# A change to a kernel

A Trainium2 kernel in raw Bass. Each change is traced through the code before it is run; then its result is given, and at the end why.

## The inputs

From the reference program:

~~~python
D_MODEL = 1024
BATCH = 1
SEQ = 512
DEPTH = 1
DEC_BATCH = 8
DEC_SEQ = 4
PAST_LEN = 256
PAGE_SIZE = 128
HEAD_DIM = 64
MIX_DIM = D_MODEL
CONV_DIM = MIX_DIM // 2
CONV_K = 3
ATTN_DIM = MIX_DIM - CONV_DIM
N_HEADS = ATTN_DIM // HEAD_DIM
N_KV_HEADS = 2
GROUP = N_HEADS // N_KV_HEADS
KV_DIM = N_KV_HEADS * HEAD_DIM
N_BRANCH = 3
CMP_BLOCK = 32
CMP_STRIDE = 16
CMP_HIDDEN = 256
SLC_BLOCK = 64
N_SEL = 16
WINDOW = 512
Q_BLOCK = 128
FORCE_SCORE = 1e4
NUM_BUCKETS = 32
MAX_DISTANCE = 128
N_GROUPS = 4
EXPERTS_PER_GROUP = 8
N_EXPERTS = N_GROUPS * EXPERTS_PER_GROUP
TOP_K = 2
D_EXPERT = 512
EXPERT_BLOCK = 128
PLE_DIM = 256
EPS = 1e-6
W_IN_COLS = 3 * CONV_DIM + ATTN_DIM + 6 * KV_DIM + N_BRANCH * N_HEADS
kernel_name = 'hymba_conv_nsa_hmoe_step'
~~~

The reference program's inputs, by name, type and shape:

~~~text
x_prompt: float32 [1, 512, 1024]
x_sample: float32 [8, 4, 1024]
p_prompt: float32 [1, 1, 512, 256]
p_sample: float32 [1, 8, 4, 256]
cache_k_cmp: float32 [1, 20, 128, 2, 64]
cache_v_cmp: float32 [1, 20, 128, 2, 64]
cache_k_slc: float32 [1, 20, 128, 2, 64]
cache_v_slc: float32 [1, 20, 128, 2, 64]
cache_k_win: float32 [1, 8, 256, 2, 64]
cache_v_win: float32 [1, 8, 256, 2, 64]
state_conv: float32 [1, 8, 2, 512]
page_table: int32 [8, 2]
w_in: float32 [1, 1024, 2840]
w_out: float32 [1, 1024, 1024]
conv_w: float32 [1, 3, 512]
norm_mix: float32 [1, 1024]
norm_ffn: float32 [1, 1024]
norm_ple: float32 [1, 1024]
q_norm: float32 [1, 64]
k_norm: float32 [1, 3, 64]
cmp_pe_k: float32 [1, 32, 64]
cmp_w1_k: float32 [1, 2048, 256]
cmp_w2_k: float32 [1, 256, 64]
cmp_pe_v: float32 [1, 32, 64]
cmp_w1_v: float32 [1, 2048, 256]
cmp_w2_v: float32 [1, 256, 64]
rel_bias: float32 [32, 8]
w_router_group: float32 [1, 1024, 4]
b_router_group: float32 [1, 4]
w_router_expert: float32 [1, 1024, 32]
b_router_expert: float32 [1, 32]
w_exp_gate: float32 [1, 32, 1024, 512]
w_exp_up: float32 [1, 32, 1024, 512]
w_exp_down: float32 [1, 32, 512, 1024]
w_ple: float32 [1, 256, 1024]
w_ple_gate: float32 [1, 1024, 1024]
b_ple_gate: float32 [1, 1024]
~~~

## The kernel

This version passes the check below. Parts that the changes do not touch are left out, as marked.

~~~python
from contextlib import ExitStack
import numpy as np
import concourse.bass as bass
from concourse import mybir
F32 = mybir.dt.float32
F32R = mybir.dt.float32r
I32 = mybir.dt.int32
ALU = mybir.AluOpType
ACT = mybir.ActivationFunctionType
X = mybir.AxisListType.X
P = 128
D = 1024
DC = D // P
SEQ, NB, NT = 512, 8, 4
NS = NB * NT
N = SEQ + NS
TP = SEQ // P
TT = TP + 1
CONV, HD, NH, NKV = 512, 64, 8, 2
G = NH // NKV
CC = CONV // P
# ... lines 22 to 30 left out
NE, NG, DE = 32, 4, 512
EG = NE // NG
SLOTS = 64
MAXOV = (2 * N - 1) // SLOTS
JOBS = NE + MAXOV + 1
OVMAX = (N - 1) // SLOTS
NOROW = 4096
# ... lines 38 to 43 stand in the diff
KEYS_S = PAST + NT
KC, VC, KS, VS, KW, VW = [i * P for i in range(6)]
C_ID, C_TRI, C_ONE, C_IO, C_DESC, C_EID, C_NM, C_HM, C_SEL, C_JB, C_SL, C_PI, C_END = np.cumsum(
    [0, P, P, P, SLOTS, NE, NE, NH, NKV, 2 * P, JOBS, JOBS, 2]).tolist()
def rows(t):
    return P if t < TP else NS
# ... lines 50 to 89 left out
        self.eng.wait_ge(self.sem, self.n)
SEMS = """
# ... lines 92 to 98 stand in the diff
ss_pT ss_pv ss_soft ss_sum ss_tr st_ok tm_done tm_norm tr_done tr_k tr_q vc_in vcmp_out vec_in w1_in
w2_in wc0 wc1 wc2 wc3 win_in winout wl0a wl0b wl0d wl1a wl1b wl1d wl2a wl2b wl2d wout_in wpg_in
wr_in ws_ok x0_in x1_in x2_in x3_e x3_h x3_in x4_in xT_done xT_ok xT_t x_tr xn_done
"""
def bcast(ap, n):
    return bass.AP(tensor=ap.tensor, offset=ap.offset, ap=[[0, P], [1, n]])
def build(nc, a, o):
    ctx = ExitStack()
    with ctx:
        base, K = 16512, 1024
        def at(name, shape, off, dt=F32):
            return nc.alloc_sbuf_tensor_at(name, shape, dt, offset=base + int(off))
# ... lines 111 to 120 left out
        xT = at("xT", [P, DC, N], 68 * K)
        mixT = at("mixT", [P, DC, N], 86 * K)
# ... lines 123 to 125 left out
        junk = at("junk", [P, D], 104 * K)
# ... lines 127 to 130 left out
        xn = at("xn", [P, 2, D], 131.5 * K)
# ... lines 132 to 135 left out
        RB = 147.5 * K
# ... lines 137 to 141 left out
        vcache = at("vcache", [P, NPG, P], RB + 8 * K)
        kcT = at("kcT", [P, NPG, P], RB + 16 * K)
        vwin = at("vwin", [P, NPG, P], RB + 24 * K)
        samp, sacur = run_of(RB + 32 * K)
        ssc = samp("ssc", [P, 2, PAST + NS])
# ... lines 147 to 154 stand in the diff
        upp = at("upp", [P, SEQ + 2], 12 * K)
        ups = at("ups", [P, NB, 2 + NT], 14.25 * K)
        nsq = at("nsq", [P, P], 137 * K)
        cs_out = at("cs_out", [18, CONV], 188 * K)
        cs_in = at("cs_in", [P, CC, 2 + 2 * NB], 46.25 * K)
# ... lines 160 to 167 left out
        lg = rsmall("lg", [P, TT, NG + NE])
# ... lines 169 to 187 left out
        xe = at("xe", [P, 2, 4, P], 72 * K)
# ... lines 189 to 192 left out
        wpg = at("wpg", [P, DC, D], 0)
# ... lines 194 to 196 left out
        hpT = at("hpT", [P, 2, DC, P], 40 * K)
        sgt = at("sgt", [P, 2, D], 94.25 * K)
        tail, tcur = run_of(142.25 * K)
        plo = tail("plo", [P, TT, D])
        bpg = tail("bpg", [P, D])
        junk2 = tail("junk2", [P, D])
# ... lines 203 to 214 stand in the diff
        ssq = small("ssq", [P, TT])
        rn = small("rn", [P, TT])
        ss12 = small("ss12", [P, 12])
        gates = small("gates", [P, TT, 24])
        w2s = small("w2s", [P, 2, HD])
        eps = small("eps", [P, 1])
        hb = small("hb", [P, 2])
        dbase = scur[0]
# ... lines 223 to 227 left out
        SM = small("SM", [P, KEYS_S])
        cmb = small("cmb", [P, 2, NCH])
# ... lines 230 to 235 stand in the diff
        tok = small("tok", [P, TT], I32)
        osam = small("osam", [P, 2, P])
        kcb, kcp, g24 = osam[:, 0, :], osam[:, 1, :], osam[:, 1, 0:24]
        upst = small("upst", [P, CC, 2 * NB])
# ... lines 240 to 253 left out
        ps = ctx.enter_context(nc.psum_tensor("ps", [P, 8, 512], F32))
        bline = nc.dram_tensor("biaslines", (NH, P, BL), F32).ap()
        hn_d = nc.dram_tensor("hn_rows", (N, D), F32).ap()
        pl_d = nc.dram_tensor("embed_rows", (SEQ, D), F32).ap()
        plq_d = nc.dram_tensor("embed_rows_sample", (P, 256), F32).ap()
        S = {n: ctx.enter_context(nc.semaphore(n)) for n in SEMS.split()}
        block = ctx.enter_context(nc.Block())
        def eye(n):
            return cst[0:n, C_ID:C_ID + n]
        kv_out = list(enumerate(("k_cmp", "v_cmp", "k_slc", "v_slc", "k_win", "v_win")))
        w_in = a["w_in"].rearrange("(p c) n -> p c n", c=DC)
        TM = [(3 * CONV, 512), (3 * CONV + 512, 512), (3 * CONV + 1024, 280)]
# ... lines 266 to 276 left out
        G0, G1, D0, D1, U0, U1 = range(6)
        SOURCE = [(WGU[0], 0), (WGU[0], 1), (WD, 0), (WD, 1), (WGU[1], 0), (WGU[1], 1)]
# ... lines 279 to 282 left out
        def load_piece(sp, slot, i, e):
            src, half = SOURCE[i]
            if isinstance(e, int):
                part = src[e, :, half, :]
            else:
                part = src[bass.ds(e, 1), :, half, :].rearrange("e p n -> p (e n)")
            sp.dma_start(W[slot][:, PLACE[slot][i], :], part).then_inc(S[f"wl{slot}{LANDED[i]}"], 16)
# ... lines 290 to 310 left out
        def overflow(eng, nov, work):
            with eng.If(nov > 0):
# ... lines 313 to 327 stand in the diff
            return 2 * (s % 2)
        def n_steps(i, kind):
# ... lines 330 to 341 left out
        def _(sp):
            def rows_in(t):
                src = a["x_prompt"][t * P:(t + 1) * P, :] if t < TP else a["x_sample"]
                sp.dma_start(h[0:rows(t), t, :], src).then_inc(S[f"x{t}_in"], 16)
            def group_in(g):
                c0, n = TM[g]
                sp.dma_start(group(g), w_in[:, :, c0:c0 + n]).then_inc(S[f"wc{TM_ORDER.index(g)}"], 16)
            def conv_in(c4):
                for j in range(3):
                    sp.dma_start(conv_w(c4)[:, :, j * P:(j + 1) * P],
                                 w_in[:, :, j * CONV + c4 * P:j * CONV + (c4 + 1) * P]).then_inc(S[f"wc{c4}"], 16)
# ... lines 353 to 363 left out
            def prompt_rows(i, nm, done):
                sp.dma_start(o[nm + "_p"].rearrange("(t p) c -> p t c", p=P),
                             kvt[:, 0:TP, i * P:(i + 1) * P]).then_inc(S[done], 16)
            rows_in(0)
            sp.dma_start(cst[:, 0:P], a["consts"][:, 0:P]).then_inc(S["wpg_in"], 16)
            c0, n = TM[1]
            sp.dma_start(group(1)[:, 0:DC // 2, :], w_in[:, 0:DC // 2, c0:c0 + n]).then_inc(S["wc0"], 16)
            rows_in(1)
            sp.dma_start(group(1)[:, DC // 2:DC, :], w_in[:, DC // 2:DC, c0:c0 + n]).then_inc(S["bpg_in"], 16)
# ... lines 373 to 376 left out
            sp.dma_start(pti[:, 0:NPG], bcast(pt, NPG)).then_inc(S["pt_in"], 16)
# ... lines 378 to 405 left out
            sp.wait_ge(S["hid_done"], 2)
# ... lines 407 to 417 left out
            sp.wait_ge(S["hid_done"], 4)
# ... lines 419 to 425 left out
            sp.wait_ge(S["cv_done"], 6)
            conv_in(3)
# ... lines 428 to 441 stand in the diff
            sp.dma_start(br[:, 0:NG], bcast(a["b_router_group"], NG)).then_inc(S["wr_in"], 16)
            sp.dma_start(br[:, NG:NG + NE], bcast(a["b_router_expert"], NE)).then_inc(S["wr_in"], 16)
            sp.wait_ge(S["ot_ok"], TP)
            for i in (G0, G1, U0, U1, D0, D1):
                load_piece(sp, 0, i, 0)
# ... lines 447 to 450 left out
            sp.dma_start(pin[:, 0:TP, :], a["p_prompt"].rearrange("(t p) n -> p t n", p=P)).then_inc(S["ple_in"], 16)
            sp.dma_start(pin[0:NS, TP, :], a["p_sample"]).then_inc(S["ple_in"], 16)
# ... lines 453 to 471 stand in the diff
                sp.wait_ge(S["f_pl"], 4 + t)
                if t < TP:
# ... lines 474 to 480 left out
            def load_gu(J):
                sp.wait_ge(S["gu_done"], 2 * (J - 3) + 1)
                load_piece(sp, J % 3, G0, J)
                load_piece(sp, J % 3, U0, J)
                sp.wait_ge(S["gu_done"], 2 * (J - 3) + 2)
# ... lines 486 to 504 left out
            sp.dma_start(bpg[:], bcast(a["b_ple_gate"], D)).then_inc(S["bpg_in"], 16)
# ... lines 506 to 530 left out
            sp.wait_ge(S["cs_outd"], 16 * 2)
            sp.wait_ge(S["f_out0"], 16 * 6)
# ... lines 533 to 538 stand in the diff
                pool.dma_start(gk0[hh * HD:(hh + 1) * HD, :], a["k_norm"][0, :].rearrange("(p x) -> p x", x=1)).then_inc(S["vec_in"], 16)
                for i in range(2):
                    pool.dma_start(gk[:, i, hh * HD:(hh + 1) * HD], bcast(a["k_norm"][i + 1, :], HD)).then_inc(S["vec_in"], 16)
# ... lines 542 to 544 left out
            pool.dma_start(mixT[0:NBUCK + 1, 0:2, 0:320], a["buckets"].rearrange("b (k n) -> b k n", k=2)).then_inc(S["vec_in"], 16)
            pool.dma_start(mixT[0:2 * NB, 2, 0:512], a["state_conv"]).then_inc(S["vec_in"], 16)
            def chunk_rows(which):
# ... lines 548 to 553 left out
                nc.gpsimd.tensor_copy(X1[:].rearrange("c (g r d) -> c r g d", g=NKV, d=HD),
                                      X1raw[:].rearrange("c (r g d) -> c r g d", g=NKV, d=HD)).then_inc(S["X_pm"], 1)
# ... lines 556 to 567 left out
            pool.wait_ge(S["hn_out"], 16 * TT)
# ... lines 569 to 579 left out
            def gather_job(J):
                pool.wait_ge(S["hadd"], J * NU)
# ... lines 582 to 589 left out
        def _(act):
            A = nc.scalar.activation
            C = ACT.Copy
            act.dma_start(gmix[:], a["norm_mix"].rearrange("(p c) -> p c", c=DC)).then_inc(S["x0_in"], 16)
            sums = []
            def root_of(x, src, n):
                A(x, src, ACT.Sqrt, scale=1.0 / n, bias=eps[0:x.shape[0], 0:1]).then_inc(S["root_ok"], 1)
            def head_roots(r, n):
                sums.append(1)
# ... lines 599 to 604 stand in the diff
                act.wait_ge(S["sq_done"], t + 1)
                root_of(rn[0:rows(t), t:t + 1], ssq[0:rows(t), t:t + 1], D)
# ... lines 607 to 632 left out
            def q_columns(t):
                r = rows(t)
                act.wait_ge(S["tr_done"], t + 1)
                A(qT[:, :, t * P:t * P + r], ps[:, 6, :].rearrange("p (g n) -> p g n", g=G)[:, :, 0:r], C,
                  scale=gq[:, 0:1]).then_inc(S["tr_q"], 1)
# ... lines 638 to 640 left out
            A(blrow[:].rearrange("p (k n) -> p k n", k=2), ps[:, 0:2, 0:320], C).then_inc(S["bl_sb"], 1)
# ... lines 642 to 650 left out
            def hidden(i):
                act.wait_ge(S["hid_b"], i + 1)
                if i:
                    act.wait_ge(S["cb_done"], i)
                for m in range(2):
                    A(hidt[:, m, :], ps[:, 4 + m, 0:2 * XC], ACT.Gelu_apprx_tanh, bias=hb[:, m:m + 1]).then_inc(S["hid_gelu"], 1)
            def conv_xh(c4):
# ... lines 658 to 660 left out
                A(xh[:].rearrange("p (k n) -> p k n", k=2), ps[:, 0:2, 0:N // 2], C).then_inc(S["cv_xh"], 1)
# ... lines 662 to 664 left out
            A(gates[:], gates[:], ACT.Exp, scale=-1.0).then_inc(S["g_exp"], 1)
# ... lines 666 to 671 left out
            def sample_exps(first):
                for u in (first, first + 1):
# ... lines 674 to 677 left out
                    A(spr[:, u % 2, 0:w], ssc[:, u % 2, 0:w], ACT.Exp, bias=st[:, u:u + 1], scale=-1.0,
                      accum_out=st[:, 8 + u:9 + u]).then_inc(S["ss_exp"], 1)
# ... lines 680 to 684 left out
            def x_half(half):
                act.wait_ge(S["x3_h"], half + 1)
                if half == 0:
                    act.wait_ge(S["cv_u"], CC - 1)
                A(xh[:, half * (N // 2):(half + 1) * (N // 2)], ps[:, 7, 0:N // 2], C).then_inc(S["x3_e"], 1)
# ... lines 690 to 701 left out
            def block_exps(i):
                nk = blocks(i)
                act.wait_ge(S["cm_sub"], i + 1)
                A(cme[:, 0:NH * nk], cms[:, 0:NH * nk], ACT.Exp).then_inc(S["cm_exp"], 1)
            def probs_columns(i, kind, j):
# ... lines 707 to 710 left out
                if i < TP - 1:
                    A(pT[0:r, n % 2, :, :], ps[0:r, 4:6, :], C).then_inc(S["b_ca"], 1)
                else:
                    A(pT[0:r, n % 2, 0, :], ps[0:r, 4, :], C).then_inc(S["b_ca"], 1)
# ... lines 715 to 776 left out
            probs_columns(3, 2, 3)
            act.wait_ge(S["kvout"], 16 * 8)
# ... lines 779 to 789 stand in the diff
                A(plT[:, :, t * P:t * P + (n - 1) * P + r].rearrange("p c (t n) -> p t c n", n=r),
                  ps[:, bank, 0:n * 2 * P].rearrange("p (t c n) -> p t c n", c=2, n=P)[:, :, :, 0:r], C).then_inc(S["f_pl"], 1)
            def projected(t):
                b = 2 * ((t + 1) % 2)
                act.wait_ge(S["f_ple"], 4 + t)
                if t >= 2:
                    act.wait_ge(S[f"pl_out{t % 2}"], 16 * (t // 2))
                if t < TP:
# ... lines 798 to 806 stand in the diff
            act.wait_ge(S["r_log"], 1)
            A(tg[:], tg[:], ACT.Exp).then_inc(S["r_exp"], 1)
            projected(0)
            act.wait_ge(S["r_e2"], 1)
            A(rs[:, 5, :], rs[:, 4, :], ACT.Exp).then_inc(S["r_exp"], 1)
# ... lines 812 to 814 left out
            def gated(J):
                b = two(J)
                act.wait_ge(S["gu_done"], J * 2 + 2)
# ... lines 818 to 820 left out
            def high_rows(J):
# ... lines 822 to 826 left out
                for k in range(2):
                    A(yk[two(J)][0:SLOTS, k * 512:(k + 1) * 512], ps[k * SLOTS:(k + 1) * SLOTS, down_bank(J), :], C)\
                        .then_inc(S["hi_ok"], 1)
# ... lines 830 to 839 left out
            def squares(t):
                r = rows(t)
                act.wait_ge(S["hadd"], n * NU + (UNIT_OF[t] - NU))
                A(junk2[0:r, :], h[0:r, t, :], ACT.Square, accum_out=ssq[0:r, t:t + 1]).then_inc(S["sq_done"], 1)
                act.wait_ge(S["sq_done"], 2 * TT + t + 1)
# ... lines 845 to 848 left out
            for n_, (t, c0, w) in enumerate([(t, 0, D) for t in range(TP - 1)] + [(TP - 1, 0, 512), (TP - 1, 512, 512), (TP, 0, 256)]):
                act.wait_ge(S["f_z"], n_ + 1)
                A(sgt[:, t % 2, c0:c0 + w], sgt[:, t % 2, c0:c0 + w], ACT.Sigmoid).then_inc(S["f_sig"], 1)
# ... lines 852 to 855 left out
        def _(pe):
            T = nc.tensor.transpose
            def mm(out, l, r, start, stop, skip=False):
                return nc.tensor.matmul(out, l, r, start=start, stop=stop, skip_group_check=skip)
# ... lines 860 to 868 stand in the diff
                for c in range(DC):
# ... lines 870 to 879 stand in the diff
                if t:
                    pe.wait_ge(S["tr_q"], t)
                    pe.wait_ge(S["tr_k"], t)
                for g in range(G):
                    T(ps[:, 6, g * P:g * P + r], qn[0:r, t % 2, g * P:(g + 1) * P], eye(r))
                T(ps[:, 7, 0:r], kvt[0:r, t, KS:KS + P], eye(r))
                T(ps[:, 7, P:P + r], kvt[0:r, t, KW:KW + P], eye(r)).then_inc(S["tr_done"], 1)
            def token_block(g, t, chunks=range(DC)):
                k = tm(g, t)
                b, w = 4 + (k - 1) % 2, group(g)
                if chunks[0] == 0:
# ... lines 891 to 901 stand in the diff
                        continue
                    for q, n in enumerate((P, P, 24) if g == 2 else (P,) * 4):
                        last = mm(ps[NS * q:NS * (q + 1), b, 0:n], xT[:, c, SEQ:N], w[:, c, P * q:P * q + n],
                                  c == 0, c == DC - 1, True)
# ... lines 906 to 912 stand in the diff
                token_block(1, t, range(DC // 2, DC))
# ... lines 914 to 927 left out
            def chunk_T(i, pp):
# ... lines 929 to 938 left out
                for hh in range(NKV):
                    cols = slice(D * hh + P * pp, D * hh + P * (pp + 1))
# ... lines 941 to 943 left out
            def compress_hidden(i, m):
                if i:
                    pe.wait_ge(S["hid_gelu"], 2)
# ... lines 947 to 958 left out
                last.then_inc(S["hid_done"], 1)
            def compress_out(i):
                pe.wait_ge(S["hid_gelu"], 2 * i + 2)
# ... lines 962 to 973 left out
            def conv(c4, j, half, between=None):
# ... lines 975 to 980 left out
                elif j == 2:
                    pe.wait_ge(S["hid_gelu"], 4)
# ... lines 983 to 1001 left out
            def sample_scores(u):
                rt = u % 2
                bank = 6 + rt
# ... lines 1005 to 1163 left out
            def probs_T(i, kind, j):
# ... lines 1165 to 1171 left out
                for m in range(NH):
                    to = slice((m % G) * P, (m % G + 1) * P)
# ... lines 1174 to 1308 left out
            probs_T(3, 2, 3)
            values(3, 2, 2)
# ... lines 1311 to 1348 stand in the diff
                    v = pin[0:r, t + k, :].rearrange("r (p c) -> r p c", c=2)
                    for c in range(2):
                        last = T(ps[:, bank, (2 * k + c) * P:(2 * k + c) * P + r], v[:, :, c], eye(r))
                last.then_inc(S["f_ple"], 1)
            def project(t, half):
# ... lines 1354 to 1356 left out
                if t == TP:
                    for c in range(2):
                        for q in range(4):
                            last = mm(ps[NS * q:NS * (q + 1), b, 0:256], plT[:, c, SEQ:N], wple[:, c, q * 256:(q + 1) * 256],
                                      c == 0, c == 1, True)
                    last.then_inc(S["f_ple"], 1)
                    return
                for c in range(2):
# ... lines 1365 to 1373 stand in the diff
            pe.wait_ge(S["asn_ok"], 1)
            every = ps[:, 7, 0:TT * NE]
            mm(every, cst[:, C_TRI:C_TRI + P], asn[:].rearrange("p t e -> p (t e)"), True, False)
            mm(every, cst[:, C_ONE:C_ONE + P], cum[:].rearrange("p t e -> p (t e)"), False, True)
            total_ = ps[:, 7, TT * NE:(TT + 1) * NE]
            mm(total_, cst[:, C_ONE:C_ONE + P], cum[:, TP, :], True, False)
            mm(total_, cst[0:NS, C_ONE:C_ONE + P], asn[0:NS, TP, :], False, True).then_inc(S["pf_done"], 1)
# ... lines 1381 to 1401 left out
            def rows_T(J):
                pe.wait_ge(S[f"gath{two(J)}"], gathered(J))
                if not isinstance(J, int):
                    pe.wait_ge(S["hT_ok"], J)
                    pe.sem_inc(S["passed"], 1)
                elif J >= 2:
                    pe.wait_ge(S["hT_ok"], J - 1)
                elif J:
                    pe.wait_ge(S["xT_done"], J)
# ... lines 1411 to 1416 left out
            def gate_up(J, part):
                slot, b = slot_of(J), two(J)
                half = part // 2
                if part == 0:
                    pe.wait_ge(S["xT_done"], J + 1)
# ... lines 1422 to 1432 left out
                if part % 2:
                    last.then_inc(S["gu_done"], 1)
            def hidden_T(J):
                pe.wait_ge(S["hm_ok"], J + 1)
                if not isinstance(J, int):
                    pe.wait_ge(S["xT_done"], J + 1)
                elif J + 1 < NE:
                    pe.wait_ge(S["xT_done"], J + 2)
                else:
                    pe.wait_ge(S["hT_ok"], J)
# ... lines 1443 to 1448 left out
            def down(J, part):
                slot, b = slot_of(J), two(J)
                if part == 0:
                    pe.wait_ge(S["hT_ok"], J + 1)
# ... lines 1453 to 1466 left out
            def combine(J, u):
# ... lines 1468 to 1472 left out
                if not isinstance(J, int) or J or u >= 3:
                    pe.wait_ge(S["hadd"], J * NU + (u - 2))
                if u == 0 and not isinstance(J, int):
                    pe.sem_inc(S["passed"], 1)
                for k in range(n_):
                    c0 = (k if half_ is None else half_) * 512
# ... lines 1479 to 1527 left out
            pe.wait_ge(S["hadd"], (L - 1) * NU - 1)
            combine_two(L - 1, 0)
            pe.wait_ge(S["hadd"], L * NU)
# ... lines 1531 to 1539 left out
            pe.wait_ge(S["hadd"], L * NU + 1)
# ... lines 1541 to 1552 left out
            def final_T(t):
                pe.wait_ge(S["hadd"], n * NU + (UNIT_OF[2] - NU if t == 0 else 0))
# ... lines 1555 to 1557 left out
                token_T(t, h[0:rows(t), t, :], 2 - 2 * (t % 2), S["f_tr"])
            final_T(0)
            for t in range(TT):
                r, b = rows(t), 4 + 2 * (t % 2)
                pe.wait_ge(S["f_hpT"], t + 1)
# ... lines 1563 to 1569 stand in the diff
                        pe.wait_ge(S[("wpg_in", "bpg_in")[half]], (32, 16 * 7)[half])
                    for c in range(DC):
                        last = mm(ps[0:r, b + half, :], hpT[:, t % 2, c, 0:r], wpg[:, c, half * 512:(half + 1) * 512],
                                  c == 0, c == DC - 1)
                    if half == 0:
                        if t == TP - 1:
                            last.then_inc(S["f_mm"], 1)
                        final_T(t + 1)
                last.then_inc(S["f_mm"], 1)
        @block.vector
        def _(dve):
            chain = Chain(dve, S["dve_chain"])
            V = nc.vector
            TTn, TS, STT = V.tensor_tensor, V.tensor_scalar, V.scalar_tensor_tensor
            roots = []
            def rms(x):
                roots.append(1)
                dve.wait_ge(S["root_ok"], len(roots))
                chain(V.reciprocal(x, x))
            def both(b, r=P):
                return ps[0:r, b:b + 2, :].rearrange("p k n -> p (k n)")
            V.memset(gates[:], 0.0)
            V.memset(eps[:], EPS).then_inc(S["eps_ok"], 1)
            for t in range(TT):
# ... lines 1594 to 1602 stand in the diff
                p0, p1 = hh * (P // 2), (hh + 1) * (P // 2)
                TS(pgi[p0:p1, 0:NB], pti[p0:p1, hh:NPG:2], float(PAGE // 2), cst[p0:p1, C_PI:C_PI + 1], ALU.mult, ALU.add)
            TS(pgi[:, NB:NB + 1], pti[:, NPG:NPG + 1], float(PAGE // STRIDE), cst[:, C_PI + 1:C_PI + 2],
# ... lines 1606 to 1608 left out
            V.tensor_copy(SM[0:NBUCK, 0:P].rearrange("p (n r) -> p n r", r=P // NH),
                          SM[0:NBUCK, P:P + NH].unsqueeze(2).broadcast_to([NBUCK, NH, P // NH])).then_inc(S["rb_ok"], 1)
# ... lines 1611 to 1613 left out
            V.tensor_copy(upst[:], ps[:, 2, 16:80].rearrange("p (c n) -> p c n", c=CC)).then_inc(S["cv_vecc"], 1)
# ... lines 1615 to 1641 left out
            def chunk_columns(i, pp):
                dve.wait_ge(S["X_tr"], 8 * i + pp + 1)
                if i and pp == 0:
                    dve.wait_ge(S["hid_done"], 2)
                V.tensor_copy(XT[:, pp, :], ps[:, 2 + pp % 2 if i else pp % 4, 0:2 * XC]).then_inc(S["X_ev"], 1)
            def hidden_bias(i):
                dve.wait_ge(S["hid_done"], 2 * i + 2)
                if i:
                    dve.wait_ge(S["hid_gelu"], 2)
                V.tensor_copy(hb[:], ps[:, 4:6, XC - 2]).then_inc(S["hid_b"], 1)
# ... lines 1652 to 1906 left out
            def tile_out(i):
                dve.wait_ge(S["b_pv"], step_of(i, 2, i) + 1)
                V.tensor_copy(mixT[:, CC:DC, i * P:(i + 1) * P], ps[:, tile_bank(i), :].rearrange("p (c n) -> p c n", c=CC))\
                    .then_inc(S["ot_ok"], 1)
# ... lines 1911 to 2004 left out
            half_columns(3, 2, 1)
# ... lines 2006 to 2034 stand in the diff
            dve.wait_ge(S["winout"], 16 * (2 * NB + 2))
            TS(e64[:], cst[:, C_EID:C_EID + NE].unsqueeze(1).broadcast_to([P, TT, NE]), float(SLOTS), None, ALU.mult)
# ... lines 2037 to 2045 stand in the diff
                last = STT(lg[0:r, t, :], ps[0:r, 6, LW * t:LW * (t + 1)], rn[0:r, t:t + 1], br[0:r, :], ALU.mult, ALU.add)
            chain(last)
            dve.sem_inc(S["lg_ok"], 1)
            def spread(x, n):
                return x.unsqueeze(2).broadcast_to([P, TT, n])
# ... lines 2051 to 2092 left out
            TTn(hotS[:], along(C_IO, SLOTS), pairs(sin, SLOTS), ALU.is_equal).then_inc(S["sl_ok"], 1)
# ... lines 2094 to 2101 left out
            def indices(j0, n, k, bank, ok):
                dve.wait_ge(S["sl_ps"], k + 1)
                TS(sidx[0:SLOTS, j0:j0 + n], ps[0:SLOTS, bank, 0:n], 2.0, 2.0 * NOROW, ALU.mult, ALU.add)
                TS(sidx[SLOTS:P, j0:j0 + n], ps[0:SLOTS, bank, 0:n], 2.0, 2.0 * NOROW + 1.0, ALU.mult, ALU.add).then_inc(S["ix_ok"], 1)
                for p0 in (0, SLOTS):
                    last = V.tensor_copy(wsl[p0:p0 + SLOTS, j0:j0 + n], ps[0:SLOTS, bank, n:2 * n])
                last.then_inc(S[ok], 1)
# ... lines 2109 to 2115 left out
            def all_slots():
# ... lines 2117 to 2121 left out
                TTn(dline[:, :, 0:SEQ].rearrange("p k (t n) -> p k t n", n=P),
                    cst[:, C_ID:C_ID + P].unsqueeze(1).unsqueeze(1).broadcast_to([P, 2, TP, P]),
                    dst[:, :, 0:TP].unsqueeze(3).broadcast_to([P, 2, TP, P]), ALU.mult)
                TTn(dline[:, :, SEQ:N], cst[:, C_ID:C_ID + NS].unsqueeze(1).broadcast_to([P, 2, NS]),
                    dst[:, :, TP:TT].broadcast_to([P, 2, NS]), ALU.mult).then_inc(S["db_ok"], 1)
            def more_tables():
                chain(V.tensor_copy(dsti[:], dst[:]))
# ... lines 2129 to 2135 stand in the diff
                TTn(RV[:, :, 1, :], RV[:, :, 1, :], pairs(wts, MAXOV), ALU.mult).then_inc(S["sl_ok"], 1)
            def job_table():
                jv = cst[:, C_EID:C_EID + MAXOV].unsqueeze(2).broadcast_to([P, MAXOV, NE])
                ev = eid.unsqueeze(1).broadcast_to([P, MAXOV, NE])
# ... lines 2140 to 2147 left out
            def x_columns(J):
                b = two(J)
                dve.wait_ge(S["x_tr"], J + 1)
                if not isinstance(J, int):
# ... lines 2152 to 2158 stand in the diff
                dve.wait_ge(S["silu_ok"], J + 1)
                for k in range(2):
                    x = sg[k * SLOTS:(k + 1) * SLOTS, b, :]
                    last = STT(x, x, w[k * SLOTS:(k + 1) * SLOTS, :], ps[SLOTS:2 * SLOTS, 0, k * 256:(k + 1) * 256], ALU.mult, ALU.mult)
                last.then_inc(S["hm_ok"], 1)
            def h_columns(J):
# ... lines 2165 to 2170 left out
                V.tensor_copy(hT[:, b, :, :].rearrange("p c s -> p (c s)"), ps[:, 3, 0:4 * SLOTS]).then_inc(S["hT_ok"], 1)
            def spots(J):
                b = two(J)
                v = cst[:, C_SL + J:C_SL + J + 1] if isinstance(J, int) else jcur[:, 0:1]
                TS(ST[:, b, :], dline[:, 0, :], v, None, ALU.is_equal).then_inc(S["st_ok"], 1)
                dve.wait_ge(S["st_ok"], J * 2 + 1)
                STT(ST[:, b, :], dline[:, 1, :], v, ST[:, b, :], ALU.is_equal, ALU.add).then_inc(S["st_ok"], 1)
            def low_rows(J):
                for k in range(2):
                    dve.wait_ge(S["hi_ok"], J * 2 + k + 1)
# ... lines 2181 to 2184 left out
            def add(J, u, n=1):
# ... lines 2186 to 2188 left out
                if half is None:
                    TTn(h[0:r, t, :], h[0:r, t, :], both(b, r), ALU.add).then_inc(S["hadd"], 1)
                else:
                    part = h[0:r, t, half * 512:(half + 1) * 512]
                    TTn(part, part, ps[0:r, b, :], ALU.add).then_inc(S["hadd"], n)
# ... lines 2194 to 2238 left out
            for t in range(TT):
                r, b = rows(t), last_banks(t)
                dve.wait_ge(S["comb"], (L - 1) * NU + 2 * (t + 1))
                TTn(h[0:r, t, :], h[0:r, t, :], both(b, r), ALU.add).then_inc(S["hadd"], 1 + (t == 2))
# ... lines 2243 to 2251 left out
            def columns(t):
                r, b = rows(t), 2 - 2 * (t % 2)
                dve.wait_ge(S["f_tr"], t + 1)
                if t >= 2:
                    dve.wait_ge(S["f_mm"], t - 1)
                TTn(hpT[:, t % 2, :, 0:r], ps[:, b:b + 2, :].rearrange("p k (c n) -> p (k c) n", n=P)[:, :, 0:r],
                    gple[:].unsqueeze(2).broadcast_to([P, DC, r]), ALU.mult).then_inc(S["f_hpT"], 1)
# ... lines 2259 to 2263 left out
            def out_of(n, gate, embed, rest):
                dve.wait_ge(S["f_sig"], n)
# ... lines 2266 to 2285 left out
            for k in range(2):
                cols = slice(k * 512, (k + 1) * 512)
# ... lines 2288 to 2338 left out
~~~

## The check

Each version is built for the chip and then run in the instruction-level simulator with its race detector on. The run must end, and the outputs must be finite and agree with the reference within bounds. A version can fail by a data race, a semaphore race, a deadlock, NaN or inf, wrong values, a read of memory that it has not written, or a refusal by the build. The simulator fills memory that was never written with NaN and refuses most reads of bytes that still belong to an earlier tile.

## Change 1, to the kernel above

~~~diff
--- before.py
+++ after.py
@@ -38,6 +38,7 @@
 PLE = 256
 EPS = 1e-6
 BIG = 1e30
+WARM = 22
 NBUCK = 32
 BREF = 511
 BL = 640
@@ -92,7 +93,7 @@
 M_in X_ev X_in X_pm X_raw X_tr a_exp a_p a_s a_soft asn_ok b_ca b_cd b_pv b_tr bl_out bl_ps bl_sb
 bpg_in cb_done cb_ok cm_exp cm_p cm_sub comb cs_out cs_outd cs_ps cst_in ct_done ct_ok cv_done cv_ok
 cv_u cv_vec cv_vecc cv_xh d_done db_ok db_ps dve_chain eps_ok f_hpT f_mm f_o f_out0 f_out1 f_pl
-f_ple f_sig f_tr f_z g_exp g_ok g_ps gath0 gath1 gu_done hT_ok hadd hi_ok hid_b hid_done hid_gelu
+f_ple f_sig f_tr f_z g_exp g_ok g_ps gath0 gath1 gu_done hT_ok hadd hi_ok hid_b hid_done hid_gelu hn_wr
 hm_ok hn_done hn_out ht_done ht_ok ht_tr ic_ok ix_ok jei_ok kc_in kcmp_out kt_done kt_ok kv_copied
 kvout lg_ok lo_ok op_done op_h ot_ok passed pf_done pg_ok pl_in pl_out0 pl_out1 ple_in pt_in r_done
 r_e2 r_exp r_log rb_ok root_ok s_qbd silu_ok sl_ok sl_ps so_ok so_ps sq_done ss_done ss_exp ss_o
@@ -147,8 +148,7 @@
         spr = samp("spr", [P, 2, PAST + NS])
         spT = samp("spT", [P, 2, 3 * P])
         assert sacur[0] <= RB + 40 * K
-        wout = at("wout", [P, DC, D], RB)
-        gffn = at("gffn", [P, D], RB + 32 * K)
+        wout = at("wout", [P, 2, DC, 512], 150.25 * K)
         hnt = at("hnt", [P, D], RB + 36 * K)
         cms = at("cms", [P, 256], RB + 36 * K)
         cme = at("cme", [P, 256], RB + 37 * K)
@@ -203,12 +203,12 @@
         wple = at("wple", [P, 2, D], 134.25 * K)
         pin = at("pin", [P, TT, PLE], 142.25 * K)
         pls = at("pls", [P, 2, D], 182.25 * K)
-        plT = at("plT", [P, 2, N], 68 * K)
         small, scur = run_of(190.5 * K)
         cst = small("cst", [P, C_END])
         gk = small("gk", [P, 2, P])
         gmix = small("gmix", [P, DC])
         gple = small("gple", [P, DC])
+        gex = small("gex", [P, 2, 4])
         gq = small("gq", [P, 1])
         gk0 = small("gk0", [P, 1])
         cwT = small("cwT", [P, 12])
@@ -230,6 +230,7 @@
         nmk = small("nmk", [P, 2, NS])
         assert scur[0] - dbase >= 2 * N * 4
         dline = at("dline", [P, 2, N], dbase)
+        plT = at("plT", [P, 2, N], dbase)
         st = small("st", [P, 40])
         gs = small("gs", [P, 2, NBR])
         att = small("att", [P, 2, 3, NH])
@@ -313,15 +314,16 @@
                 with eng.Fori(NE, nov + NE) as J:
                     work(J)
             return nov + NE
-        def token_cols(dve, done, t, gain, b, ok):
-            r = rows(t)
-            dve.wait_ge(done, t + 1)
-            src = ps[:, b:b + 2, :].rearrange("p k (c n) -> p (k c) n", n=P)[:, :, 0:r]
-            to = xT[:, :, t * P:t * P + r]
-            if gain is None:
-                nc.vector.tensor_copy(to, src).then_inc(ok, 1)
-            else:
-                nc.vector.tensor_tensor(to, src, gain[:].unsqueeze(2).broadcast_to([P, DC, r]), ALU.mult).then_inc(ok, 1)
+        def turn(t):
+            return 0 if t == TP else t + 1
+        def summed(t, half=1):
+            return 1 if t == TP else 2 + half * TP + t
+        def turn_bank(t):
+            return 0 if t == TP - 1 else 4
+        def halves(t):
+            return ((0, DC // 2), (DC // 2, DC)) if t == 0 else ((0, DC),)
+        def row_step(t, k=0):
+            return t + 1 + (t > 0) + k
         def first_pair(i, kind):
             return 9 * i + (0, 1, 5)[kind]
         def pair_bank(s):
@@ -428,14 +430,16 @@
             for nm in ("k_win", "v_win"):
                 sp.dma_start(o[nm + "_s"][:, 0:PAST - NT, :], a["cache_" + nm][:, NT:PAST, :]).then_inc(S["winout"], 16)
             sp.wait_ge(S["ss_pv"], 6)
-            sp.dma_start(gffn[:], bcast(a["norm_ffn"], D)).then_inc(S["wout_in"], 16)
             sp.dma_start(gmix[:], a["norm_ffn"].rearrange("(p c) -> p c", c=DC)).then_inc(S["wout_in"], 16)
+            sp.dma_start(gex[:], a["norm_ffn"].rearrange("(k p c) -> p k c", k=2, c=4)).then_inc(S["wout_in"], 16)
             sp.wait_ge(S["b_tr"], step_of(2, 2, 2) + 1)
-            sp.dma_start(wout[:, 0:CC, :], a["w_out"][0:CONV, :].rearrange("(c p) n -> p c n", p=P)).then_inc(S["wout_in"], 16)
-            for hh in range(NKV):
-                sp.dma_start(wout[hh * HD:(hh + 1) * HD, CC:DC, :],
-                             a["w_out"][CONV + hh * G * HD:CONV + (hh + 1) * G * HD, :].rearrange("(g d) n -> d g n", d=HD))\
-                    .then_inc(S["wout_in"], 16)
+            for half in range(2):
+                cols = slice(half * 512, (half + 1) * 512)
+                sp.dma_start(wout[:, half, 0:CC, :], a["w_out"][0:CONV, cols].rearrange("(c p) n -> p c n", p=P)).then_inc(S["wout_in"], 16)
+                for hh in range(NKV):
+                    sp.dma_start(wout[hh * HD:(hh + 1) * HD, half, CC:DC, :],
+                                 a["w_out"][CONV + hh * G * HD:CONV + (hh + 1) * G * HD, cols].rearrange("(g d) n -> d g n", d=HD))\
+                        .then_inc(S["wout_in"], 16)
             sp.wait_ge(S["cs_outd"], 16 * 2)
             sp.dma_start(wr[:, :, 0:NG], a["w_router_group"].rearrange("(p c) n -> p c n", c=DC)).then_inc(S["wr_in"], 16)
             sp.dma_start(wr[:, :, NG:NG + NE], a["w_router_expert"].rearrange("(p c) n -> p c n", c=DC)).then_inc(S["wr_in"], 16)
@@ -453,19 +457,15 @@
             sp.dma_start(wple[:], a["w_ple"].rearrange("(p c) n -> p c n", c=2)).then_inc(S["ple_in"], 16)
             for i in (G0, U0, G1):
                 load_piece(sp, 1, i, 1)
-            def rows_out(t):
-                sp.wait_ge(S["hn_done"], t + 1)
-                sp.dma_start(hn_d[t * P:t * P + rows(t), :], hnt[0:rows(t), :]).then_inc(S["hn_out"], 16)
-            for t in range(TP - 1):
-                rows_out(t)
-            sp.wait_ge(S["op_done"], TT)
+            sp.wait_ge(S["op_done"], summed(TP - 1, 0))
+            load_piece(sp, 2, U0, 2)
+            load_piece(sp, 2, G1, 2)
+            sp.wait_ge(S["op_done"], summed(TP - 1))
             load_piece(sp, 1, D0, 1)
-            for i in (U0, G1, U1):
-                load_piece(sp, 2, i, 2)
-            rows_out(TP - 1)
-            rows_out(TP)
+            load_piece(sp, 2, U1, 2)
+            load_piece(sp, 2, D0, 2)
+            sp.wait_ge(S["sq_done"], 2 * TT)
             load_piece(sp, 1, D1, 1)
-            load_piece(sp, 2, D0, 2)
             sp.wait_ge(S["f_ple"], 3)
             load_piece(sp, 2, G0, 2)
             for t in range(TT):
@@ -533,6 +533,7 @@
             sp.wait_ge(S["f_out1"], 16 * 3)
         @block.gpsimd
         def _(pool):
+            pool.wait_ge(S["x1_in"], 16)
             pool.dma_start(gple[:], a["norm_ple"].rearrange("(p c) -> p c", c=DC)).then_inc(S["vec_in"], 16)
             for hh in range(NKV):
                 pool.dma_start(gq[hh * HD:(hh + 1) * HD, :], a["q_norm"].rearrange("(p x) -> p x", x=1)).then_inc(S["vec_in"], 16)
@@ -599,6 +600,7 @@
                 act.wait_ge(S["ss_sum"], len(sums))
                 root_of(ss12[0:r, 0:n], ss12[0:r, 0:n], HD)
             act.wait_ge(S["eps_ok"], 1)
+            A(hb[:, 0:1], eps[:], ACT.Sqrt)
             for t in range(TT):
                 act.wait_ge(S[f"x{t}_in"], 16 if t else 32)
                 A(sq[0:rows(t), :], h[0:rows(t), t, :], ACT.Square, accum_out=ssq[0:rows(t), t:t + 1]).then_inc(S["sq_done"], 1)
@@ -779,11 +781,20 @@
             act.wait_ge(S["kcmp_out"], 16)
             act.wait_ge(S["vcmp_out"], 16)
             act.wait_ge(S["winout"], 16 * (2 * NB + 2))
-            for t in range(TT):
-                act.wait_ge(S["op_h"], t + 1)
-                A(junk[0:rows(t), :], h[0:rows(t), t, :], ACT.Square, accum_out=ssq[0:rows(t), t:t + 1]).then_inc(S["sq_done"], 1)
-                act.wait_ge(S["sq_done"], TT + t + 1)
-                root_of(rn[0:rows(t), t:t + 1], ssq[0:rows(t), t:t + 1], D)
+            def root_rows(t):
+                r = rows(t)
+                act.wait_ge(S["op_h"], summed(t))
+                A(junk[0:r, :], h[0:r, t, :], ACT.Square, accum_out=ssq[0:r, t:t + 1]).then_inc(S["sq_done"], 1)
+                act.wait_ge(S["sq_done"], TT + turn(t) + 1)
+                root_of(rn[0:r, t:t + 1], ssq[0:r, t:t + 1], D)
+            def normed_rows(t):
+                r = rows(t)
+                act.wait_ge(S["hn_done"], turn(t) + 1)
+                if turn(t):
+                    act.wait_ge(S["hn_out"], 16 * turn(t))
+                A(hnt[0:r, :], h[0:r, t, :], C, scale=rn[0:r, t:t + 1]).then_inc(S["hn_wr"], 1)
+                act.wait_ge(S["hn_wr"], turn(t) + 1)
+                act.dma_start(hn_d[t * P:t * P + r, :], hnt[0:r, :]).then_inc(S["hn_out"], 16)
             def embed_T(step, t, n, bank):
                 act.wait_ge(S["f_ple"], step)
                 r = P if n > 1 else NS
@@ -798,9 +809,19 @@
                     A(pls[:, t % 2, :].rearrange("p (k n) -> p k n", k=2), ps[:, b:b + 2, :], C).then_inc(S["f_pl"], 1)
                 else:
                     A(pls[:, t % 2, 0:256], ps[:, b, 0:256], C).then_inc(S["f_pl"], 1)
+            root_rows(TP)
+            normed_rows(TP)
+            for t in range(TP - 1):
+                root_rows(t)
+                if t:
+                    normed_rows(t - 1)
+            root_rows(TP - 1)
+            embed_T(1, 0, 2, 2)
+            normed_rows(TP - 2)
+            embed_T(2, 2, 2, 4)
+            embed_T(3, TP, 1, 5)
+            normed_rows(TP - 1)
             act.wait_ge(S["r_done"], TT)
-            for t in range(0, TT, 2):
-                embed_T(t // 2 + 1, t, min(2, TT - t), (4, 5, 0)[t // 2])
             act.wait_ge(S["hn_out"], 16 * TT)
             act.wait_ge(S["ht_done"], TT)
             act.wait_ge(S["lg_ok"], 1)
@@ -860,9 +881,13 @@
             def quarters(bank, x, w):
                 for c in range(DC):
                     for q in range(4):
-                        last = mm(ps[NS * q:NS * (q + 1), bank, 0:D // 4], x[:, c, :], w[:, c, q * (D // 4):(q + 1) * (D // 4)],
+                        last = mm(ps[NS * q:NS * (q + 1), bank, 0:D // 4], x[:, c, :], w[q // 2][:, c, (q % 2) * (D // 4):(q % 2 + 1) * (D // 4)],
                                   c == 0, c == DC - 1, True)
                 return last
+            pe.wait_ge(S["eps_ok"], 1)
+            zero = gates[:].rearrange("p t n -> p (t n)")
+            for k in range(WARM):
+                mm(ps[0:TT * 24, 7, 0:TT * 24], zero, zero, True, True)
             pe.wait_ge(S["wpg_in"], 16)
             def token_T(t, src, b, done):
                 v = src.rearrange("r (p c) -> r p c", c=DC)
@@ -870,10 +895,15 @@
                     last = T(ps[:, b + c // 4, (c % 4) * P:(c % 4) * P + rows(t)], v[:, :, c], eye(rows(t)))
                 last.then_inc(done, 1)
             def row_T(t):
-                pe.wait_ge(S["xn_done"], t + 1)
+                r, b = rows(t), 2 * (t % 2)
                 if t >= 2:
-                    pe.wait_ge(S["xT_ok"], t - 1)
-                token_T(t, xn[0:rows(t), t % 2, :], 2 * (t % 2), S["xT_t"])
+                    pe.wait_ge(S["xT_ok"], row_step(t - 2, t == 2))
+                v = xn[0:r, t % 2, :].rearrange("r (p c) -> r p c", c=DC)
+                for k, (c0, c1) in enumerate(halves(t)):
+                    pe.wait_ge(S["xn_done"], row_step(t, k))
+                    for c in range(c0, c1):
+                        last = T(ps[:, b + c // 4, (c % 4) * P:(c % 4) * P + r], v[:, :, c], eye(r))
+                    last.then_inc(S["xT_t"], 1)
             def heads_T(t):
                 r = rows(t)
                 pe.wait_ge(S["tm_norm"], t + 1)
@@ -891,11 +921,12 @@
                     if t == 0:
                         pe.wait_ge(S[f"wc{TM_ORDER.index(g)}"], 16)
                     if g == TM_ORDER[0]:
-                        pe.wait_ge(S["xT_ok"], t + 1)
+                        pe.wait_ge(S["xT_ok"], row_step(t))
                     if k > 2:
                         pe.wait_ge(S["kv_copied"], k - 2)
                 elif t == 0:
                     pe.wait_ge(S["bpg_in"], 16)
+                    pe.wait_ge(S["xT_ok"], row_step(0, 1))
                 for c in chunks:
                     if t < TP:
                         last = mm(ps[:, b, 0:TM[g][1]], xT[:, c, t * P:(t + 1) * P], w[:, c, :], c == 0, c == DC - 1)
@@ -906,7 +937,13 @@
                 if chunks[-1] == DC - 1:
                     last.then_inc(S["tm_done"], 1)
             row_T(0)
-            for t in range(TT):
+            token_block(1, 0, range(DC // 2))
+            row_T(1)
+            token_block(1, 1, range(DC // 2))
+            token_block(1, 0, range(DC // 2, DC))
+            row_T(2)
+            token_block(1, 1, range(DC // 2, DC))
+            for t in range(2, TT):
                 token_block(1, t, range(DC // 2))
                 if t + 1 < TT:
                     row_T(t + 1)
@@ -1311,38 +1348,24 @@
             values(3, 2, 3)
             def route(t):
                 r = rows(t)
-                pe.wait_ge(S["ht_ok"], t + 1)
+                pe.wait_ge(S["ht_ok"], turn(t) + 1)
                 for c in range(DC):
                     last = mm(ps[0:r, 6, (NG + NE) * t:(NG + NE) * (t + 1)], xT[:, c, t * P:t * P + r], wr[:, c, :],
                               c == 0, c == DC - 1)
                 last.then_inc(S["r_done"], 1)
             def next_T(t):
-                pe.wait_ge(S["op_h"], t + 1)
-                if t:
-                    pe.wait_ge(S["ht_ok"], t)
-                token_T(t, h[0:rows(t), t, :], 4, S["ht_done"])
-            pe.wait_ge(S["wout_in"], 80)
-            pe.wait_ge(S["ot_ok"], TP)
-            for t in range(TP):
-                if t >= 2:
-                    pe.wait_ge(S["op_h"], t - 1)
-                for half in range(2):
-                    for c in range(DC):
-                        last = mm(ps[:, 2 * (t % 2) + half, :], mixT[:, c, t * P:(t + 1) * P],
-                                  wout[:, c, half * 512:(half + 1) * 512], c == 0, c == DC - 1)
+                pe.wait_ge(S["op_h"], summed(t))
+                if turn_bank(t) and turn(t):
+                    pe.wait_ge(S["ht_ok"], turn(t))
+                token_T(t, h[0:rows(t), t, :], turn_bank(t), S["ht_done"])
+            def out_block(t, half):
+                if half:
+                    pe.wait_ge(S["op_h"], summed(t, 0))
+                else:
+                    pe.wait_ge(S["ot_ok"], max(t + 1, TP - 1))
+                for c in range(DC):
+                    last = mm(ps[:, t, :], mixT[:, c, t * P:(t + 1) * P], wout[:, half, c, :], c == 0, c == DC - 1)
                 last.then_inc(S["op_done"], 1)
-                if t == 1:
-                    pe.wait_ge(S["wr_in"], 64)
-                if t:
-                    next_T(t - 1)
-                if t >= 2:
-                    route(t - 2)
-            next_T(TP - 1)
-            quarters(0, mixT[:, :, SEQ:N], wout).then_inc(S["op_done"], 1)
-            route(TP - 2)
-            next_T(TP)
-            route(TP - 1)
-            route(TP)
             def embed_T(t, n, bank):
                 for k in range(n):
                     r = rows(t + k)
@@ -1365,9 +1388,32 @@
                     last = mm(ps[:, b + half, :], plT[:, c, t * P:(t + 1) * P], wple[:, c, half * 512:(half + 1) * 512], c == 0, c == 1)
                 if half:
                     last.then_inc(S["f_ple"], 1)
+            pe.wait_ge(S["wout_in"], 16 * 8)
+            pe.wait_ge(S["ot_ok"], TP - 1)
+            quarters(6, mixT[:, :, SEQ:N], (wout[:, 0, :, :], wout[:, 1, :, :])).then_inc(S["op_done"], 1)
+            out_block(0, 0)
+            out_block(1, 0)
+            next_T(TP)
+            out_block(2, 0)
+            pe.wait_ge(S["wr_in"], 64)
+            route(TP)
+            out_block(3, 0)
+            out_block(0, 1)
+            out_block(1, 1)
+            next_T(0)
+            out_block(2, 1)
+            next_T(1)
+            route(0)
+            out_block(3, 1)
+            next_T(2)
+            route(1)
             pe.wait_ge(S["ple_in"], 48)
-            for t in range(0, TT, 2):
-                embed_T(t, min(2, TT - t), (4, 5, 0)[t // 2])
+            embed_T(0, 2, 2)
+            next_T(3)
+            route(2)
+            embed_T(2, 2, 4)
+            embed_T(TP, 1, 5)
+            route(3)
             project(0, 0)
             project(0, 1)
             project(1, 0)
@@ -1563,7 +1609,7 @@
                 if t >= 2:
                     pe.wait_ge(S["f_z"], t - 1)
                 if t == TP:
-                    quarters(b, hpT[:, t % 2, :, 0:NS], wpg).then_inc(S["f_mm"], 1)
+                    quarters(b, hpT[:, t % 2, :, 0:NS], (wpg[:, :, 0:512], wpg[:, :, 512:D])).then_inc(S["f_mm"], 1)
                     break
                 for half in range(2):
                     if t == 0:
@@ -1594,9 +1640,15 @@
                 r = rows(t)
                 rms(rn[0:r, t:t + 1])
                 if t >= 2:
-                    dve.wait_ge(S["xT_t"], t - 1)
-                TS(xn[0:r, t % 2, :], h[0:r, t, :], rn[0:r, t:t + 1], None, ALU.mult).then_inc(S["xn_done"], 1)
-                token_cols(dve, S["xT_t"], t, gmix, 2 * (t % 2), S["xT_ok"])
+                    dve.wait_ge(S["xT_t"], row_step(t - 2, t == 2))
+                chunks = [x.rearrange("r (p c) -> r p c", c=DC) for x in (xn[0:r, t % 2, :], h[0:r, t, :])]
+                for c0, c1 in halves(t):
+                    TS(chunks[0][:, :, c0:c1], chunks[1][:, :, c0:c1], rn[0:r, t:t + 1], None, ALU.mult).then_inc(S["xn_done"], 1)
+                src = ps[:, 2 * (t % 2):2 * (t % 2) + 2, :].rearrange("p k (c n) -> p (k c) n", n=P)
+                for k, (c0, c1) in enumerate(halves(t)):
+                    dve.wait_ge(S["xT_t"], row_step(t, k))
+                    TTn(xT[:, c0:c1, t * P:t * P + r], src[:, c0:c1, 0:r],
+                        gmix[:, c0:c1].unsqueeze(2).broadcast_to([P, c1 - c0, r]), ALU.mult).then_inc(S["xT_ok"], 1)
             dve.wait_ge(S["cst_in"], 16)
             dve.wait_ge(S["pt_in"], 32)
             for hh in range(2):
@@ -2006,29 +2058,45 @@
             half_columns(3, 2, 2)
             half_columns(3, 2, 3)
             tile_out(3)
-            dve.wait_ge(S["wout_in"], 80)
+            dve.wait_ge(S["wout_in"], 16 * 8)
             dve.wait_ge(S["wr_in"], 64)
-            def normed_rows(t):
-                r = rows(t)
-                rms(rn[0:r, t:t + 1])
-                if t:
-                    dve.wait_ge(S["hn_out"], 16 * t)
-                STT(hnt[0:r, :], h[0:r, t, :], rn[0:r, t:t + 1], gffn[0:r, :], ALU.mult, ALU.mult).then_inc(S["hn_done"], 1)
-            for t in range(TP):
-                dve.wait_ge(S["op_done"], t + 1)
-                TTn(h[:, t, :], h[:, t, :], both(2 * (t % 2)), ALU.add).then_inc(S["op_h"], 1)
-                if t:
-                    token_cols(dve, S["ht_done"], t - 1, gmix, 4, S["ht_ok"])
-                if t < TP - 1:
-                    normed_rows(t)
-            token_cols(dve, S["ht_done"], TP - 1, gmix, 4, S["ht_ok"])
-            dve.wait_ge(S["op_done"], TT)
+            def root_of_rows(t):
+                roots.append(1)
+                dve.wait_ge(S["root_ok"], len(roots))
+                x = rn[0:rows(t), t:t + 1]
+                V.reciprocal(x, x).then_inc(S["hn_done"], 1)
+            def add_block(t, half):
+                dve.wait_ge(S["op_done"], summed(t, half))
+                part = h[:, t, half * 512:(half + 1) * 512]
+                TTn(part, part, ps[:, t, :], ALU.add).then_inc(S["op_h"], 1)
+            def columns_of(t):
+                r, b = rows(t), turn_bank(t)
+                dve.wait_ge(S["ht_done"], turn(t) + 1)
+                TTn(xT[:, :, t * P:t * P + r], ps[:, b:b + 2, :].rearrange("p k (c n) -> p (k c) n", n=P)[:, :, 0:r],
+                    gmix[:].unsqueeze(2).broadcast_to([P, DC, r]), ALU.mult).then_inc(S["ht_ok"], 1)
+            dve.wait_ge(S["op_done"], 1)
             for q in range(4):
                 part = h[0:NS, TP, q * (D // 4):(q + 1) * (D // 4)]
-                last = TTn(part, part, ps[NS * q:NS * (q + 1), 0, 0:D // 4], ALU.add)
+                last = TTn(part, part, ps[NS * q:NS * (q + 1), 6, 0:D // 4], ALU.add)
             last.then_inc(S["op_h"], 1)
-            normed_rows(TP - 1)
-            token_cols(dve, S["ht_done"], TP, gmix, 4, S["ht_ok"])
+            add_block(0, 0)
+            root_of_rows(TP)
+            add_block(1, 0)
+            columns_of(TP)
+            add_block(2, 0)
+            add_block(3, 0)
+            add_block(0, 1)
+            add_block(1, 1)
+            columns_of(0)
+            root_of_rows(0)
+            add_block(2, 1)
+            columns_of(1)
+            root_of_rows(1)
+            add_block(3, 1)
+            columns_of(2)
+            root_of_rows(2)
+            columns_of(3)
+            root_of_rows(3)
             dve.wait_ge(S["kvout"], 16 * 8)
             dve.wait_ge(S["kcmp_out"], 16)
             dve.wait_ge(S["vcmp_out"], 16)
@@ -2037,9 +2105,9 @@
             for k in range(2):
                 TS(tokf[:, k, :], tok[:], float(-NOROW), None, ALU.add)
             V.memset(cum[:, 0, :], 0.0)
-            V.memset(lg[:], 0.0)
-            normed_rows(TP)
+            chain(V.memset(lg[:], 0.0))
             dve.wait_ge(S["r_done"], TT)
+            dve.wait_ge(S["hn_done"], TT)
             LW = NG + NE
             for t in range(TT):
                 r = rows(t)
@@ -2129,7 +2197,6 @@
                 chain(TS(dsti[:], dsti[:], SLOTS - 1, None, ALU.bitwise_and))
                 chain(V.tensor_copy(sin[:], dsti[:]))
                 chain(TTn(jst[:], dst[:], sin[:], ALU.subtract))
-                dve.wait_ge(S["f_ple"], 8)
                 TTn(hotV[:], along(C_IO, SLOTS), pairs(sin, SLOTS), ALU.is_equal)
                 chain(TTn(RV[:, :, 1, :], along(C_JB + NE, MAXOV), pairs(jst, MAXOV), ALU.is_equal))
                 chain(TTn(RV[:, :, 0, :], RV[:, :, 1, :], pairs(tokf, MAXOV), ALU.mult))
@@ -2152,7 +2219,8 @@
                     dve.wait_ge(S["gu_done"], J * 2)
                 elif J >= 2:
                     dve.wait_ge(S["gu_done"], J * 2 - 2)
-                V.tensor_copy(xe[:, b, :, :].rearrange("p c s -> p (c s)"), ps[:, 3, :]).then_inc(S["xT_done"], 1)
+                TTn(xe[:, b, :, :].rearrange("p c (k s) -> p c k s", k=2), ps[:, 3, :].rearrange("p (c k s) -> p c k s", k=2, s=SLOTS),
+                    gex[:].rearrange("p k c -> p c k").unsqueeze(3).broadcast_to([P, 4, 2, SLOTS]), ALU.mult).then_inc(S["xT_done"], 1)
             def times_up(J):
                 b = two(J)
                 w = wsl[:, J:J + 1] if isinstance(J, int) else jcur[:, 1:2]
~~~

### Trace

1. The hunks, in order.
 - `WARM = 22`; new semaphore `hn_wr`.
 - `wout` becomes [P, 2, DC, 512] at 150.25K and `gffn` goes. `plT` moves from 68K to `dbase`. `gex` is added.
 - `token_cols` is replaced by `turn`, `summed`, `turn_bank`, `halves`, `row_step`.
 - SP: `wout_in` loads by half; `rows_out` goes; slot loads wait on `op_done` and `sq_done`.
 - Pool: a wait on `x1_in`. ACT: Sqrt into `hb`, then `root_rows`, `normed_rows`, earlier `embed_T`.
 - PE: warm matmuls in bank 7; split `row_T`; new order of output blocks, `next_T`, `route`, `embed_T`.
 - DVE: split normalisation, half adds, `f_ple` wait removed, `x_columns` multiplies by `gex`.

2. Space. `wout` is 2·8·512·4 = 32 KiB, so 150.25K to 182.25K. `pin` (5 KiB) ends at 147.25K; `hnt` spans 183.5K to 187.5K. Does the new top of `wout` hit live sample data? is replaced: `ssc` starts at 179.5K and `spr` at 181.75K. The loads follow `sp.wait_ge(S["ss_pv"], 6)`, which previously admitted `gffn` onto 179.5K to 183.5K, and also the later `b_tr` wait. `pls` overlaps `hnt` at 183.5K, but `projected(0)` follows `act.wait_ge(S["hn_out"], 16 * TT)`. Closed. `gex` adds 32 bytes.

3. Load count. `gmix`, `gex` and 2·3 pieces make 8 DMAs, 128. PE and DVE both wait `16 * 8`, so `gex` is landed before `x_columns`.

4. Warm matmuls. `zero` is [128, 120], output [120, 120] in bank 7. `gates` is memset on DVE before the `eps` memset that raises `eps_ok`; the Trainium skill describes VectorE's queue as strict FIFO. `heads_T` later writes bank 7 on the same PE, whose matmuls complete in order. ACT's Sqrt into `hb` writes a location whose next DVE write waits on `hid_done`, far downstream of ACT's later `sq_done`. The Pool wait needs 16 from `rows_in(1)`, issued by SP near its start; it can finish.

5. Split rows. `row_step`: t=0 gives 1 and 2; t=1 gives 3; t=2 gives 4; t=4 gives 6. Two increments for t=0 and one each after that match. At t=2 `row_step(0, 1)` = 2 frees both halves of `xn` slot 0 and banks 0, 1; at t=3 the value is 3. At t=0 DVE reads bank 0 for chunks 0..3 while PE may write bank 1. `token_block(1, 0, ...)` waits 1, then 2 before its second half. Could the interleaving mix two accumulations? Provided `tm` counts 1 and 2, b is bank 4 and bank 5, and `tm_done` still rises in t order. Closed on the printed lines; `tm` itself is left out.

6. Output blocks. `op_done` rises: quarters 1, half 0 gives 2..5, half 1 gives 6..9. `summed(3, 0)` = 5, `summed(3)` = 9, `summed(TP)` = 1. DVE raises `op_h` in that same order. `out_block(0, 1)` waits `op_h` 2, so bank 0 was read. Quarters use bank 6 after `ot_ok` 3; tile 3's bank is in an omitted `tile_bank`.

7. Transposes. `next_T` order TP, 0, 1, 2, 3 gives turns 0..4. Bank 4 pairs wait `ht_ok` 1, 2, 3 for t=0..2. t=3 uses banks 0, 1, whose adds end at `op_h` 7, and it waits for 9. `embed_T(0, 2, 2)` uses bank 2: its add is `op_h` 8, awaited by `next_T(2)`. Bank 4 for `embed_T(2, 2, 4)` follows `route(2)`, which waits `ht_ok` 4. Bank 5 likewise. `project(1, 0)` on bank 0 follows `route(3)`, `ht_ok` 5. `route` in bank 6 follows the quarter adds through `next_T(TP)`.

8. Deadlock. ACT `normed_rows(TP)` needs `hn_done` 1, raised after `add_block(0, 0)`. `root_rows(3)` needs `op_h` 9; DVE reaches `add_block(3, 1)` after `root_of_rows(1)`, which needs only ACT's earlier `root_rows(1)`. `embed_T(1, ...)` needs PE past `next_T(2)` and `route(1)`, `ht_ok` 3. `normed_rows(TP - 1)` needs `hn_done` 5, after `columns_of(3)`, whose `ht_done` 5 precedes PE's `route(3)`. No cycle.

9. `hnt`: each turn after 0 waits `hn_out` 16·turn, and the ACT DMA waits `hn_wr`. `lg` reads `rn` after `hn_done` 5 as well as `r_done` 5. Copy with a [P, 1] scale already appears in `q_columns`. SP's `sq_done` 10 is TT + 5, the last `root_rows`.

10. Gain. `hnt` now lacks `norm_ffn`; `x_columns` restores it with `gex[p, k, c]` = element 512k + 4p + c. The operands are [P, 4, 2, 64], one from PSUM. Three free dimensions on a `tensor_tensor` already appear in the `dline` product. Row 2·token + k gathered with k in the upper 64 slots matches the `indices` lines. The feature order in `rows_T` is left out.

11. `plT` at `dbase` coincides fully with `dline`: both are 2·544·4 = 4352 bytes. ACT writes it after `op_h` 9, behind the attention users of `SM` and `cmb`. PE reads it in `project`, of which the last calls come after `pf_done`, in omitted lines. DVE writes `dline` in `all_slots`. Does anything order that write after `project(TP)`? The diff removes `dve.wait_ge(S["f_ple"], 8)` from `more_tables`; that line stood before `hotV`. The five lines opening `all_slots` and the PE calls after `pf_done` are left out, so this neither closes nor becomes a finding. The same holds for `hotV`'s address.

12. SP slot loads: `load_piece(sp, 2, U0, 2)` and G1 go in after half 0 of `wout`, U1 and D0 after half 1. Two 8 KiB pieces fill each 16 KiB half exactly; `PLACE` is omitted.

13. Weighing: counts, banks and waits printed all agree. The riskiest new access is `dline` over `plT`, a possible data race on unseen lines. Among visible accesses the riskiest is `embed_T(2, 2, 4)` on bank 4, closed by `pe.wait_ge(S["ht_ok"], turn(t) + 1)` in `route(2)`. The forecast is a pass, with a race as the main alternative.

Verdict before the run: it passes the check (chance of passing: 66 in 100).

### Result

The version passed the check. It also gave the right result on a Trainium2 chip.

## Why change 1 passed

A near version failed with a data race:

~~~text
RaceCondition: Single-core race (core 0)
WRITE(lg_102) without proper synchronization with prior op WRITE(lg_102) which is DVE instruction #560, but this WRITE is only synchronized with DVE instructions through #555.
Prior Instruction I-6294 : DVE Memset out=[dt.float32@lg_102_set:[[180, 128], [1, 180]]] mode=Const constant=0 
[cut]
~~~

From that version to this one:

~~~diff
--- before.py
+++ after.py
@@ -2106,5 +2106,5 @@
                 TS(tokf[:, k, :], tok[:], float(-NOROW), None, ALU.add)
             V.memset(cum[:, 0, :], 0.0)
-            V.memset(lg[:], 0.0)
+            chain(V.memset(lg[:], 0.0))
             dve.wait_ge(S["r_done"], TT)
             dve.wait_ge(S["hn_done"], TT)
~~~

The easiest break was the clearing of `lg` before the logits are written into it. In the old kernel `V.memset(lg[:], 0.0)` was followed by `normed_rows(TP)`, whose `rms` ended in `chain(V.reciprocal(x, x))`. `Chain` ends in `self.eng.wait_ge(self.sem, self.n)`, so DVE waited on an instruction behind the memset.

The change removes that call. Its new wait, `dve.wait_ge(S["hn_done"], TT)`, is raised by reciprocals in `root_of_rows` that all stand before the memset, so it cannot cover it. `chain(V.memset(lg[:], 0.0))` restores the wait before `STT(lg[0:r, t, :], ...)`.

The near version lacks only that `chain`. Its message names the prior write as DVE #560, `Memset` on `lg`, and says the later WRITE is synchronized only through #555. Counting back over the `cum` memset, two `tokf` writes and `e64`, #555 is likely the reciprocal of `root_of_rows(TP - 1)`. The later write is likely the first `STT` into `lg`.

The deciding rule comes from the message: program order on DVE does not count as ordering two writes of the same bytes; a wait or an explicit drain must. The Trainium skill's VectorE page says the like of a read after a write on one engine, and does not speak of two writes. This version also ran correctly on a chip; the near version on a chip is not run.

The trace in hindsight. The bank and semaphore counts of steps 5 to 8 recount correctly and carried the forecast. The risk shown by the near version was missed: step 9 checks only the `rn` read by the `lg` writes, not the memset of `lg` just before, nor the chained reciprocal removed with `normed_rows(TP)`. Steps 5, 6, 10, 11 and 12 lean on left-out lines (`tm`, `tile_bank`, `rows_T`, `all_slots`, `PLACE`). The pass settles for the simulator the doubts about `dline` over `plT` and about dropping `dve.wait_ge(S["f_ple"], 8)`. The chip run shows a right result only.

To carry over. When a change removes a block from a VectorE queue, list the completion waits hidden in its helpers, and check that two writes of one buffer on either side of it still have a wait raised after the first.
